# A change to a kernel

A Trainium2 kernel in raw Bass. Each change is traced through the code before it is run; then its result is given, and at the end why.

## The inputs

From the reference program:

~~~python
D_MODEL = 2048
BATCH = 1
SEQ = 256
DEPTH = 1
N_META = 16
BLOCK_Q = 128
ROPE_THETA = 500000.0
EPS = 1e-6
N_DIFF_HEADS = 8
DIFF_HEAD_DIM = 64
DIFF_V_DIM = 2 * DIFF_HEAD_DIM
DIFF_ROT_DIM = DIFF_HEAD_DIM // 4
N_FOX_HEADS = 8
FOX_HEAD_DIM = 128
N_BRANCH = 2
DIFF_QK_W = N_DIFF_HEADS * 2 * DIFF_HEAD_DIM
DIFF_V_W = N_DIFF_HEADS * DIFF_V_DIM
FOX_W = N_FOX_HEADS * FOX_HEAD_DIM
W_IN_SPLITS = (DIFF_QK_W, DIFF_QK_W, DIFF_V_W, FOX_W, FOX_W, FOX_W, N_FOX_HEADS, D_MODEL, D_MODEL)
W_IN_COLS = sum(W_IN_SPLITS)
PEER_HEADS = 8
PEER_N_KEYS = 128
PEER_N_EXPERTS = PEER_N_KEYS * PEER_N_KEYS
PEER_KEY_DIM = 128
PEER_HALF = PEER_KEY_DIM // 2
PEER_TOPK = 16
PEER_CHUNK = 128
kernel_name = 'hybrid_diff_fox_peer_meta'
_drawn_inputs = setup_inputs
def setup_inputs(seed: int = 0) -> dict:
    key = jax.random.key(seed)
    ks = jax.random.split(key, 24)
    f32 = jnp.float32
    nrm = lambda k, shape, sc: jax.random.normal(k, shape, f32) * sc
    L_ = DEPTH
    return {
        'x': nrm(ks[0], (BATCH, SEQ, D_MODEL), 1.0),
        'meta_tokens': nrm(ks[1], (N_META, D_MODEL), 1.0),
        'norm_mix_g': 1.0 + nrm(ks[2], (L_, D_MODEL), 0.02),
        'w_in': nrm(ks[3], (L_, D_MODEL, W_IN_COLS), D_MODEL ** -0.5),
        'b_forget': 2.0 + nrm(ks[4], (L_, N_FOX_HEADS), 0.5),
        'b_gate': nrm(ks[5], (L_, N_BRANCH, D_MODEL), 0.02),
        'diff_q_norm_g': 1.0 + nrm(ks[6], (L_, DIFF_HEAD_DIM), 0.02),
        'diff_k_norm_g': 1.0 + nrm(ks[7], (L_, DIFF_HEAD_DIM), 0.02),
        'fox_q_norm_g': 1.0 + nrm(ks[8], (L_, FOX_HEAD_DIM), 0.02),
        'fox_k_norm_g': 1.0 + nrm(ks[9], (L_, FOX_HEAD_DIM), 0.02),
        'lambda_q1': nrm(ks[10], (L_, DIFF_HEAD_DIM), 0.1),
        'lambda_k1': nrm(ks[11], (L_, DIFF_HEAD_DIM), 0.1),
        'lambda_q2': nrm(ks[12], (L_, DIFF_HEAD_DIM), 0.1),
        'lambda_k2': nrm(ks[13], (L_, DIFF_HEAD_DIM), 0.1),
        'diff_subln_g': 1.0 + nrm(ks[14], (L_, DIFF_V_DIM), 0.02),
        'w_branch_diff': nrm(ks[15], (L_, DIFF_V_W, D_MODEL), DIFF_V_W ** -0.5),
        'w_branch_fox': nrm(ks[16], (L_, FOX_W, D_MODEL), FOX_W ** -0.5),
        'w_out': nrm(ks[17], (L_, D_MODEL, D_MODEL), D_MODEL ** -0.5),
        'norm_peer_g': 1.0 + nrm(ks[18], (L_, D_MODEL), 0.02),
        'peer_w_query': nrm(ks[19], (L_, D_MODEL, PEER_HEADS * PEER_KEY_DIM), D_MODEL ** -0.5),
        'peer_sub_keys': nrm(ks[20], (L_, PEER_HEADS, 2, PEER_N_KEYS, PEER_HALF), PEER_HALF ** -0.5),
        'peer_expert_u': nrm(ks[21], (L_, PEER_N_EXPERTS, D_MODEL), D_MODEL ** -0.5),
        'peer_expert_v': nrm(ks[22], (L_, PEER_N_EXPERTS, D_MODEL), PEER_HEADS ** -0.5),
    }
def setup_inputs(seed=0):
    import zlib
    import numpy as np
    out = dict(_drawn_inputs(seed))
    spreads = {}
    factors = {'b_gate': 5.61,
     'diff_q_norm_g': 3.004,
     'diff_k_norm_g': 3.153,
     'fox_q_norm_g': 17.527,
     'fox_k_norm_g': 18.597,
     'lambda_q1': 6.328,
     'diff_subln_g': 9.302,
     'norm_peer_g': 11.389}
    for name, (base, spread) in spreads.items():
        noise = np.random.default_rng([zlib.crc32(name.encode()), seed]).standard_normal(out[name].shape)
        drawn = base * np.exp(spread * noise) if base else spread * noise
        out[name] = __import__('jax').numpy.asarray(drawn.astype(out[name].dtype))
    for name, factor in factors.items():
        out[name] = (out[name] * factor).astype(out[name].dtype)
    return out
~~~

## The kernel

This version passes the check below. Parts that the changes do not touch are left out, as marked.

~~~python
import numpy as np
from contextlib import ExitStack
import concourse.bass as bass
from concourse import mybir
F32 = mybir.dt.float32
F32R = mybir.dt.float32r
U32 = mybir.dt.uint32
BF16 = mybir.dt.bfloat16
ACT = mybir.ActivationFunctionType
ALU = mybir.AluOpType
AX = mybir.AxisListType
ds = bass.ds
P = 128
D = 2048
KC = D // P
META = 16
T = 256
L = META + T
HEADS = 8
PER_HEAD = 10
NK = 128
TOPK = 16
NSEL = HEADS * TOPK
TD = 192
TS = T - TD
# ... lines 26 to 30 left out
HALF = 1024
# ... lines 32 to 34 left out
B_BRANCH, B_OUT, B_QUERY, B_U, B_V = KC, KC, HEADS, NK, NK
F_BRANCH = B_W_IN
F_OUT = F_BRANCH + B_BRANCH
F_QUERY = F_OUT + B_OUT
F_U = F_QUERY + B_QUERY
F_V = F_U + B_U
# ... lines 41 to 57 left out
    at, out = 0, {}
# ... lines 59 to 63 left out
    at, width = columns(CONSTS)
# ... lines 65 to 99 left out
        self.eng, self.sem, self.base, self.n = eng, sem, 0, 0
# ... lines 101 to 115 left out
def hybrid_layer(nc, stream, u_cols, u_rows, v_rows, x_t, params, consts, h1_rows, gates_at, cum_at, out):
    with ExitStack() as ctx:
        def sb(name, cols, dt=F32):
            return ctx.enter_context(nc.sbuf_tensor(name, [P, cols], dt))
        def sem(name):
            return ctx.enter_context(nc.semaphore(name))
        arena = sb("arena", NK * T)
        xr = sb("xr", 2 * KC * L, F32R)
        raw = sb("raw", 4 * HALF)
        whi = sb("whi", 4 * HALF, F32R)
        wlo = sb("wlo", 2 * HALF, F32R)
        small = sb("small", 1472)
        psum = ctx.enter_context(nc.psum_tensor("psum", [P, 8 * 512], F32))
        def bank(b, a=0, w=512):
            return psum[:, b * 512 + a:b * 512 + a + w]
# ... lines 131 to 169 left out
        wf_all = whi[:, HALF:HALF + WF_W * KC].rearrange("p (k c) -> p k c", c=WF_W)
# ... lines 171 to 197 left out
        rows = r_o.again().take(2 * D)
# ... lines 199 to 202 left out
        st = Region(NK * TD - 8 * TD - 4 * HEADS * NK, NK * TD - 8 * TD).take(4 * HEADS * NK).rearrange(
            "p (h b c n) -> p h b c n", h=HEADS, b=2, c=2)
        late = Region(NK * TD - 8 * TD, NK * TD)
# ... lines 206 to 213 left out
        last_chunk = Region(NK * TD - TD, NK * TD)
# ... lines 215 to 231 left out
        top = Region(NK * TD, NK * T)
        got = [top.take(D) for _ in range(RING)]
        acc = got[2]
        x_rows = psum[:, 4 * 512:4 * 512 + D]
        x_twice = h1T[:, 0:KC // 2, :].rearrange("p k t -> p (k t)").rearrange("p (k r t) -> p k r t", r=2, t=TS)
        slots = [raw[:, 0:D], raw[:, D:2 * D], top.take(D)]
        gate_in = [small[:, 2 * n * TD:2 * (n + 1) * TD] for n in range(2)]
# ... lines 239 to 241 left out
        W = arena[:, 0:NK * TD].rearrange("p (c t) -> p c t", c=NK)
        xhi, xlo = (xr[:, n * KC * L:(n + 1) * KC * L].rearrange("p (k t) -> p k t", k=KC) for n in range(2))
        x_both = xr[:, 0:2 * KC * L].rearrange("p (z k t) -> p k z t", z=2, k=KC)
        y_both = xr[:, 0:2 * KC * T].rearrange("p (z k t) -> p k z t", z=2, k=KC)
        yhi, ylo = (xr[:, n * KC * T:(n + 1) * KC * T].rearrange("p (k t) -> p k t", k=KC) for n in range(2))
        z_all = xr[:, 0:2 * KC * T].rearrange("p (z g k t) -> p z k g t", z=2, g=T // TS, k=KC)
        zhi, zlo = (z_all[:, z] for z in range(2))
        z_sparse = xr[:, 0:2 * KC * T].rearrange("p (z g n) -> p z g n", z=2, g=T // TS)[:, :, TD // TS, :]
        lows = [wlo.rearrange("p (z n) -> p z n", z=2), z_sparse]
        W_AT = (2 * KC * T, 0)
        Whi = [xr[:, a:a + TD] for a in W_AT]
# ... lines 253 to 258 stand in the diff
        LO_SPLIT = B_U - 24
        SUMMED = KC - 3
        BEFORE = 12
        def route_at(t, m):
            n = t * 8 + m
            return n * 3 // 4 - BEFORE if t < 2 else 1 + (n - 16) * TURN // 8
        def row_at(n):
            if n < 46:
                return 6 + n * 22 // 5
            if n < ROWS:
                return 207 + (n - 46) * 27 // 10
            return 2 * B_U + 8 + (n - ROWS) * (2 * B_V - 20) // ROWS
# ... lines 271 to 279 left out
        ROUTE_STEPS = {m: [(t, k) for t in range(ROUTES) for k in range(8) if route_at(t, k) == m]
                       for m in range(-BEFORE, 2 * B_U)}
# ... lines 282 to 284 left out
        h1_low, h1_high, res, low_rows = arena[:, D:2 * D], arena[:, 2 * D:3 * D], got[0], got[1]
        U_BANKS = (0, 1, 2, 3)
        def score_bank(h, c):
            return bank(2 + c, h % 2 * 2 * NK, 2 * NK)
        def f(ap):
            return ap.bitcast(F32)
        block_landed = [sem(f"block_landed{s}") for s in range(3)]
        landed = [sem(f"half_landed{s}") for s in range(4)]
        hi_done, lo_done, half_done = sem("hi_done"), sem("lo_done"), sem("half_multiplied")
# ... lines 294 to 325 left out
        acc_in, acc_moved, sparse_out, low_sb, low_products = (
            sem("accumulator_in"), sem("accumulator_moved"), sem("sparse_rows_summed"), sem("low_rows_in_sbuf"),
            sem("low_rows_multiplied"))
        res_sb, last_products = sem("high_rows_in_sbuf"), sem("last_products")
        low_bank_idle, low_residual, residual_in = (
            sem("low_banks_idle"), sem("low_residual_in_psum"), sem("residual_in_psum"))
        scattered = [sem(f"gates_scattered{b}") for b in range(2)]
        first_gates = [sem(f"first_gates_in{n}") for n in range(2)]
        gates_in, scaled = [sem(f"gates_in{n}") for n in range(2)], sem("weights_gated")
        o_ms, o_std_done, heads_normed = sem("head_out_mean_square"), sem("head_out_std"), sem("head_out_normed")
        w_hi, w_lo = sem("expert_weight_hi"), sem("expert_weight_lo")
        rows_back = [sem(f"h1_rows_back{n}") for n in range(2)]
        out_sb, stored = sem("out_in_sbuf"), sem("stored")
        block = ctx.enter_context(nc.Block())
        def hi_half(act, base, k):
            s = k % 4
            act.wait_ge(landed[s], base * 4 + 16 * (k // 4 + 1))
            nc.scalar.activation(whi[:, s * HALF:(s + 1) * HALF], raw[:, s * HALF:(s + 1) * HALF],
                                 ACT.Copy).then_inc(hi_done, 1)
        def lo_half(dve, base, k):
            s = k % 4
            dve.wait_ge(hi_done, base + k + 1)
            nc.vector.tensor_tensor(wlo[:, k % 2 * HALF:(k % 2 + 1) * HALF], raw[:, s * HALF:(s + 1) * HALF],
# ... lines 349 to 371 stand in the diff
                sp.dma_start(xT[:, 4 * n:4 * n + 4, :].rearrange("p k t -> p (k t)"),
                             x_t[:, 4 * n * L:4 * (n + 1) * L]).then_inc(x_loaded[n], 16)
            def load(h, s):
                sp.dma_start(raw[:, s * HALF:(s + 1) * HALF], stream[ds(h, 1), :, :].rearrange("a p n -> (a p) n")
                             ).then_inc(landed[s], 16)
            load_x(0)
            sp.dma_start(p_sb[:, 0:KC], params[:, 0:KC]).then_inc(g_loaded, 16)
            load_x(1)
            load(0, 0)
# ... lines 381 to 384 left out
            sp.dma_start(c_sb[:, 0:FIRST_CONSTS], consts[:, 0:FIRST_CONSTS]).then_inc(first_loaded, 16)
            load(3, 3)
            sp.dma_start(p_sb[:, KC:], params[:, KC:]).then_inc(params_loaded, 16)
            sp.dma_start(c_sb[:, FIRST_CONSTS:], consts[:, FIRST_CONSTS:]).then_inc(loaded, 16)
            with sp.Fori(0, F_U // 2 - 1) as i:
                for s in range(4):
                    sp.wait_ge(lo_done, i * 4 + (s + 1))
                    load(i * 4 + (4 + s), s)
            def load_block(b):
                sp.dma_start(slots[b % 3], u_blocks[b] if b < B_U else v_blocks[b - B_U]).then_inc(block_landed[b % 3], 16)
            def load_gates(p):
                sp.dma_start(gate_in[p % 2], gates_at[:, 2 * p:2 * p + 2, :].rearrange("p c t -> p (c t)")
                             ).then_inc(gates_in[p % 2], 16)
            def move_picks(h):
                sp.wait_ge(picked[1], h + 1)
                if h > 1:
                    sp.wait_ge(moved[h % 2], 64 * (h // 2))
                at = slice(h * NS, (h + 1) * NS)
                for dst, side in ((dense, 0), (sparse, 1)):
                    for j in range(2):
                        sp.dma_start(dst[j * TS:(j + 1) * TS, :, at],
                                     mixed[h][side * TS:(side + 1) * TS, :, j * NS:(j + 1) * NS]).then_inc(moved[h % 2], 16)
            for s in range(4):
                n = 2 * F_U - 4 + s
                sp.wait_ge(lo_done, n + 1)
# ... lines 410 to 412 left out
            sp.wait_ge(x_rows_ps, 1)
            load_block(2)
            for n in range(B_U + B_V - 3):
                sp.wait_ge(lo_done, 2 * F_U + 2 * n + 2)
                load_block(n + 3)
                for h in range(HEADS):
                    if h and n == (route_at(2 * h, 7) + 5) // 2:
                        move_picks(h)
                c = n - B_U
# ... lines 422 to 428 stand in the diff
                if c % 2 == 0 and 0 <= c < B_V - 4:
                    sp.wait_ge(scaled, c + 2)
                    load_gates(c // 2 + 2)
# ... lines 432 to 440 stand in the diff
        def _(pe):
            mm = nc.tensor.matmul
            def mul_half(base, k, acc, hi, lo, start, stop, split={}):
                s = k % 4
                pe.wait_ge(hi_done, base + k + 1)
                for c in range(8):
                    if c in split:
                        pe.wait_ge(split_lo, split[c])
                    w = whi[:, s * HALF + c * P:s * HALF + (c + 1) * P]
                    mm(acc, w, hi[c], start=start and c == 0, stop=False)
                    mm(acc, w, lo[c], start=False, stop=False)
                pe.wait_ge(lo_done, base + k + 1)
                s = k % 2
                for c in range(8):
                    last = mm(acc, wlo[:, s * HALF + c * P:s * HALF + (c + 1) * P], hi[c],
                              start=False, stop=stop and c == 7)
                last.then_inc(half_done, 1)
            def pair_half(base, k, b, both, hi, start, stop, split={}):
                s = k % 4
                pe.wait_ge(hi_done, base + k + 1)
                for c in range(8):
                    if c in split:
                        pe.wait_ge(split_lo, split[c])
                    mm(bank(b), whi[:, s * HALF + c * P:s * HALF + (c + 1) * P], both[c], start=start and c == 0, stop=False)
                pe.wait_ge(lo_done, base + k + 1)
                s = k % 2
                for c in range(8):
                    last = mm(bank(b, 0, T), wlo[:, s * HALF + c * P:s * HALF + (c + 1) * P], hi[c],
                              start=False, stop=stop and c == 7)
                last.then_inc(half_done, 1)
            def pair_block(base, k, b_free, b, both, hi, split=None):
                pe.wait_ge(bank_free, b_free)
                first, second = {}, {}
                if split is not None:
                    first, second = ({a - c: split + n + 1 for n, (a, _) in enumerate(PIECES) if c <= a < c + 8}
# ... lines 476 to 478 left out
            def mul_block(base, k, b_free, acc, hi, lo, split=None):
                pe.wait_ge(bank_free, b_free)
                first, second = {}, {}
                if split is not None:
                    first, second = ({a - c: split + n + 1 for n, (a, b) in enumerate(PIECES) if c <= a < c + 8}
# ... lines 484 to 489 left out
            for k in range(16):
                mm(bank(5, 0, P), blank, blank, start=True, stop=True)
            def factor_and_forget():
                pe.wait_ge(wf_rest, 1)
                for k in range(KC):
                    if k == KC // 2:
                        pe.wait_ge(first_loaded, 16)
                        pe.wait_ge(sums_done, 1)
                        for n in range(4):
                            last = mm(bank(7, 0, L), C["mean2048"], x_sq[:, 0, n, :], start=n == 0, stop=n == 3)
                        last.then_inc(ms_done, 1)
                    mm(psum[0:WF_W, 6 * 512:6 * 512 + L], wf_all[:, k, :], xhi[:, k, :], start=k == 0, stop=k == KC - 1,
                       skip_group_check=True)
                    last = mm(psum[0:HEADS, 6 * 512:6 * 512 + L], wf_hi[:, k, :], xlo[:, k, :], start=False, stop=k == KC - 1,
                              skip_group_check=True)
# ... lines 505 to 512 left out
            def head(i, first):
                for p in range(PER_HEAD):
# ... lines 515 to 521 left out
                    if p == 2:
                        pe.wait_ge(squared, i * 4 + 2)
                        pe.wait_ge(o_ready, i * 2 + 1)
                        mm(bank(2, 0, T), C["mean64"], sq("dq"), start=True, stop=True)
                        mm(bank(3, 0, L), C["mean64"], sq("dk"), start=True, stop=True).then_inc(head_ms, 1)
                    if p == 4:
                        pe.wait_ge(squared, i * 4 + 4)
                        mm(bank(2, T, T), C["mean128"], sq("fq"), start=True, stop=True)
                        mm(bank(4, 0, L), C["mean128"], sq("fk"), start=True, stop=True).then_inc(head_ms, 1)
# ... lines 531 to 551 left out
                    if p in (7, 8):
                        j, b = p - 7, (3, 4)[p - 7]
                        pe.wait_ge(prob_ready, i * 2 + j + 1)
                        src = prob[0 if j == 0 else 2]
# ... lines 556 to 564 left out
                    if p in (8, 9):
# ... lines 566 to 569 left out
                        if j:
                            mm(bank(7, 0, T), C["mean128"], o_sq, start=True, stop=True).then_inc(o_ms, 1)
# ... lines 572 to 612 left out
            def head_scores(h):
# ... lines 614 to 616 left out
                for b in range(2):
                    for c in range(2):
                        r = slice(64 * c, 64 * c + 64)
                        last = mm(score_bank(h, c)[:, b * NK:(b + 1) * NK], qT[r, h, b * P:(b + 1) * P],
# ... lines 621 to 633 left out
            def low(q, c):
                return lows[q % 2][:, c // 8, c % 8 * P:(c % 8 + 1) * P]
            def expert_block(base, b, q):
                hi_w, at = whi[:, q % 2 * D:(q % 2 + 1) * D], U_BANKS[q]
# ... lines 638 to 641 left out
                pe.wait_ge(hi_done, base * 2 + 2 * b + 2)
                for c in range(KC):
                    mm(bank(at, 0, 2 * TD), hi_w[:, c * P:(c + 1) * P], z_all[:, :, c, 0:TD // TS, :], start=c == 0, stop=False)
                pe.wait_ge(lo_done, base * 2 + 2 * b + 1)
                for c in range(KC):
                    if c == KC // 2:
                        pe.wait_ge(lo_done, base * 2 + 2 * b + 2)
                    last = mm(bank(at, 0, TD), low(q, c), zhi[:, c, 0:TD // TS, :], start=False, stop=c == KC - 1)
                last.then_inc(half_done, 2)
            for b in range(4):
                expert_block(F_U, b, b)
                if b == 0:
                    head_scores(HEADS - 1)
            with pe.Fori(0, B_U // 4 - 1) as i:
                for q in range(4):
                    expert_block(i * 4 + F_U, 4 + q, q)
            def value_block(base, c, first, idle=None, residual=None):
                q = c % 2
                hi_w = whi[:, q * D:(q + 1) * D]
                def part(b, j, at, weights, low_part, begin, end):
                    for n in range(2):
                        src = lows[q][:, j, n * 512:(n + 1) * 512] if low_part else hi_w[:, (2 * j + n) * 512:(2 * j + n + 1) * 512]
                        last = mm(at[:, (b * 4 + j * 2 + n) * 512:(b * 4 + j * 2 + n + 1) * 512], weights, src,
                                  start=begin, stop=end, skip_group_check=True)
                    return last
                pe.wait_ge(w_hi, base + c + 1)
                pe.wait_ge(hi_done, base * 2 + 2 * F_V + 2 * c + 2)
                if first:
                    pe.wait_ge(bank_free, F_V)
                part(0, 0, psum, Whi[q][:, 0:P], False, first, False)
                if first:
                    pe.wait_ge(bank_free, 2 + F_V)
                part(0, 1, psum, Whi[q][:, 0:P], False, first, False)
                pe.wait_ge(w_lo, base + c + 1)
                if first:
                    pe.wait_ge(row_used, ROWS)
                if residual is None:
                    for j in range(2):
                        part(0, j, psum, Wlo[q][:, 0:P], False, False, False)
                        part(1, j, psum, Wboth[q], False, first, False)
                else:
                    part(0, 0, psum, Wlo[q][:, 0:P], False, False, False)
                    part(0, 1, psum, Wlo[q][:, 0:P], False, False, False)
                    part(1, 1 - residual, psum, Wboth[q], False, False, False)
                    pe.wait_ge(low_residual, residual + 1)
                    part(1, residual, psum, Wboth[q], False, False, False)
                pe.wait_ge(lo_done, base * 2 + 2 * F_V + 2 * c + 2)
                for j in range(2):
                    last = part(1, j, psum[0:TS, :], Whi[q][:, P:TD], True, False, True)
                    if j == idle:
                        last.then_inc(low_bank_idle, 1)
                for j in range(2):
# ... lines 694 to 727 stand in the diff
            ch = Chain(act, act_s)
            eps = C["eps"]
            act.nop().then_inc(bank_free, 2)
            act.nop().then_inc(o_ready, 1)
            act.wait_ge(blank_set, 1)
            A(scal[:, 9:10], blank[:, 0:1], ACT.Identity)
            act.wait_ge(g_loaded, 16)
            for n, (a, b) in enumerate(PIECES):
                act.wait_ge(x_loaded[a // 4], 16)
# ... lines 737 to 749 left out
            act.wait_ge(half_done, 2)
            A(wf_hi, wf, ACT.Copy)
            A(wf_pad.rearrange("p k (r h) -> p k r h", h=HEADS), spread(wf.unsqueeze(2), 2, WF_LO // HEADS - 1),
              ACT.Copy).then_inc(wf_split, 1)
# ... lines 754 to 759 left out
            def forget_gates():
                A(fg[3][0:HEADS, :], psum[WF_LO:WF_W, 6 * 512:6 * 512 + L], ACT.Copy).then_inc(forget_low, 1)
# ... lines 762 to 768 left out
            def head(i, first):
                for p in range(PER_HEAD):
                    if p == 9:
                        act.wait_ge(half_done, i * 20 + 2 * p + 1)
                        hi_half(act, i * 20, 2 * p + 4)
                        A(sm[:, 18:19], C["eps"], ACT.Sqrt)
                    act.wait_ge(half_done, i * 20 + 2 * p + 2)
                    if p in (0, 2):
                        at, n = QK_AT[names[p]]
                        A(qk_raw[:, at:at + n], bank(p % 2, T, T), ACT.Copy).then_inc(low_copied, 1)
                    elif p > 5:
                        g = i * 4 + (p - 6)
                        A(gates[:, ds(g, 1), :].rearrange("p a t -> p (a t)"), bank(p % 2, T, T), ACT.Copy
# ... lines 782 to 803 left out
                    if p == 4:
                        act.wait_ge(head_normed, i * 2 + 1)
                        for a, b in ((0, 32), (32, 0), (64, 96), (96, 64)):
                            last = A(rope_a[a:a + 32, :], qk[b:b + 32, 0:T + L], ACT.Copy)
# ... lines 808 to 816 left out
                    if p in (5, 6):
# ... lines 818 to 820 left out
                        A(v[j][:, 0:2 * P], bank(b, 0, 2 * P), ACT.Copy).then_inc(v_ready, 1)
# ... lines 822 to 828 left out
                    if p in (8, 9):
# ... lines 830 to 833 left out
                        A(oT[:, ds(i, 1), j, :].rearrange("p a t -> p (a t)"), bank(2, j * T, T),
                          ACT.Copy).then_inc(o_ready, 1)
# ... lines 836 to 839 left out
            for a, b in PIECES:
                if a == HEADS:
                    act.wait_ge(heads_normed, HEADS)
                A(yhi[:, a:b, :], oT[:, a % HEADS:a % HEADS + b - a, 0 if a >= HEADS else 1, :],
                  ACT.Copy).then_inc(split_hi, 1)
# ... lines 845 to 849 left out
            def branch_low(i, m):
                q, j = m // 2, m % 2
                act.wait_ge(bank_free, i * 2 + (F_BRANCH + q + 2))
                A(br[j], bank(2 * (1 - j) + q, T, T), ACT.Copy).then_inc(low_copied, 1)
            def branch_hi(i, m):
                act.wait_ge(half_done, i * 4 + (2 * F_BRANCH + m + 1))
# ... lines 856 to 868 left out
            for a, b in PIECES:
                if a == HEADS:
                    act.wait_ge(half_done, 2 * F_OUT)
                    branch_low(last, 3)
                act.wait_ge(bank_free, 2 + F_BRANCH + b)
                A(yhi[:, a:b, :], merged[:, a:b, :], ACT.Copy).then_inc(split_hi, 1)
            hi_half(act, last * 4 + 2 * F_BRANCH, 7)
            A(scal[:, 8:9], C["one"][:, 0:1], ACT.Sqrt)
            with act.Fori(0, B_OUT // 2) as i:
                for q in range(2):
                    for j in range(2):
                        act.wait_ge(half_done, i * 4 + (2 * F_OUT + 2 * q + j + 1))
# ... lines 881 to 888 left out
            A(rows[:, D + HALF:2 * D], bank(0, 0, HALF), ACT.Copy).then_inc(rows_act, 1)
            for a, b in PIECES:
                act.wait_ge(normed, b)
                A(zhi[:, a:b], h2[:, a:b, :].rearrange("p k (g t) -> p k g t", t=TS), ACT.Copy).then_inc(split_hi, 1)
            act.wait_ge(rows_ps, 3)
            A(rows[:, 0:D], bank(2, 0, D), ACT.Copy)
            A(rows[:, D:D + HALF], bank(6, 0, HALF), ACT.Copy).then_inc(rows_act, 1)
# ... lines 896 to 898 left out
            A(x_twice, spread(h2[:, :, TD:T].unsqueeze(2), 2, 2), ACT.Copy).then_inc(x_doubled, 1)
            def head_scores(h):
# ... lines 901 to 905 left out
                for c in range(2):
                    last = A(st[:, h, :, c, :], score_bank(h, c).rearrange("p (b n) -> p b n", b=2), ACT.Copy)
                last.then_inc(scores_sb, 1)
            def route_scores(t):
                act.wait_ge(scores_sb, t // 2 + 1)
                act.wait_ge(sc_taken, t + 1)
                A(sc, st[:, t // 2, 1 - t % 2, :, :], ACT.Copy).then_inc(sc_ready, 1)
# ... lines 913 to 915 left out
            for q in range(B_QUERY):
                act.wait_ge(half_done, 2 * F_QUERY + 2 * q + 2)
                A(qT[:, q, :], bank(q % 2, T, T), ACT.Copy).then_inc(low_copied, 1)
# ... lines 919 to 933 left out
            def gelu(n):
                act.wait_ge(bank_free, F_U + n + 3)
# ... lines 936 to 942 left out
            def weight_hi(chunk, q):
                act.wait_ge(scaled, chunk + 1)
                A(Whi[q], one_weight(chunk), ACT.Copy)
                A(Wagain[q], one_weight(chunk)[:, P:TD], ACT.Copy).then_inc(w_hi, 1)
            for n in range(B_U):
                if n == B_U - 1:
                    weight_hi(0, 0)
                act.wait_ge(half_done, 2 * F_U + 2 * n + 2)
                if n == 0:
                    head_scores(HEADS - 1)
                if n == B_U - 1:
                    act.wait_ge(scattered[0], 16 * TOPK * (HEADS - 2))
                A(one_weight(n), bank(U_BANKS[n % 4], TD, TD), ACT.Copy).then_inc(low_part, 1)
                hi_block(act, n + 2)
                if n:
                    gelu(n - 1)
                route_helps(n)
                if n == B_U - 1:
                    gelu(n)
            weight_hi(1, 1)
# ... lines 963 to 969 stand in the diff
            act.wait_ge(row_used, 2 * ROWS)
            for j in range(2):
                act.wait_ge(low_products, j + 1)
                A(low_rows[0:TS, j * HALF:(j + 1) * HALF], psum[TS:P, 2048 + j * HALF:2048 + (j + 1) * HALF],
                  ACT.Copy).then_inc(low_sb, 1)
# ... lines 975 to 984 stand in the diff
            nc.gpsimd.memset(zeros, 0.0).then_inc(zero_set, 1)
            pool.wait_ge(cum_done, 1)
            pool.dma_start(cum_at, fg[2][0:HEADS, :]).then_inc(cum_stored, 16)
            pool.wait_ge(cum_stored, 16)
            def load_keys(a, b):
                pool.dma_start(cum_keys[:, a * L:b * L], cum_at[a:b, :].rearrange("h t -> (h t)").unsqueeze(0)
                               .broadcast_to([P, (b - a) * L])).then_inc(cum_moved, 16)
            load_keys(0, 1)
# ... lines 993 to 996 left out
            def mask_head(h):
                pool.wait_ge(masked, 3 * h)
                for n, keys in enumerate(KEYS):
                    at = slice(n * KEYS[0], n * KEYS[0] + keys)
                    nc.gpsimd.tensor_tensor(fox_mask[:, at], C["mask"][:, at], cum_keys[:, h * L:h * L + keys],
                                            ALU.subtract).then_inc(mask_keys, 1)
                for n, keys in enumerate(KEYS):
                    at = slice(n * KEYS[0], n * KEYS[0] + keys)
                    pool.wait_ge(mask_keys, 2 * h + n + 1)
                    last = nc.gpsimd.tensor_scalar(fox_mask[:, at], fox_mask[:, at],
                                                   cum_queries[:, n * HEADS + h:n * HEADS + h + 1], None, ALU.add)
# ... lines 1008 to 1014 left out
            width = NK * TD // HEADS
# ... lines 1016 to 1036 left out
            def scatter(b, at, gate):
                pool.indirect_dma_start(every, bass.IndirectOffsetOnAxis(at.bitcast(U32), 0), gate, None,
                                        compute_op=ALU.add).then_inc(scattered[b], 16)
# ... lines 1040 to 1053 left out
            for m in range(-BEFORE, 2 * B_U):
# ... lines 1055 to 1074 left out
        def _(dve):
# ... lines 1076 to 1092 left out
            def square_sum():
                square_pair(2)
                V.tensor_tensor(x_sq[:, 0], x_sq[:, 0], x_sq[:, 2], ALU.add).then_inc(sums_done, 1)
                dve.wait_ge(wf_split, 1)
                V.tensor_tensor(wf_lo, wf, f(wf_hi), ALU.subtract).then_inc(wf_rest, 1)
# ... lines 1098 to 1120 left out
            def forget_sums():
# ... lines 1122 to 1129 left out
                V.tensor_tensor_scan(e_, C["one"][0:HEADS, :].broadcast_to([HEADS, L]), z, 0.0, ALU.mult,
                                     ALU.add).then_inc(cum_done, 1)
                dve.wait_ge(padding_set, 1)
            def head(i, first):
# ... lines 1134 to 1145 left out
                def evict(p):
                    if p in PAIRS:
# ... lines 1148 to 1153 left out
                        V.tensor_tensor(into, bank(p % 2, 0, T), into, ALU.add).then_inc(bank_free, 1)
# ... lines 1155 to 1161 left out
                for p in range(PER_HEAD):
                    for j in range(2):
                        dve.wait_ge(half_done, i * 20 + 2 * p + j + 1)
# ... lines 1165 to 1188 left out
                        if (p, j) == (4, 1):
# ... lines 1190 to 1193 left out
                            V.tensor_tensor(qk[:, 0:T + L], rope_b, rope_a, ALU.add).then_inc(roped, 1)
# ... lines 1195 to 1250 left out
            def piece_lo(src, n, count):
                a, b = PIECES[n]
                dve.wait_ge(split_hi, count + n + 1)
                V.tensor_tensor(ylo[:, a:b, :], src, f(yhi[:, a:b, :]), ALU.subtract).then_inc(split_lo, 1)
# ... lines 1255 to 1257 left out
            def merge_product(i, q, j):
                dve.wait_ge(half_done, i * 4 + (2 * F_BRANCH + 2 * q + j + 1))
# ... lines 1260 to 1267 left out
            def merge_sum(i, q):
                V.tensor_tensor(merged[:, ds(i * 2 + q, 1), :].rearrange("p a t -> p (a t)"), br[0], br[1],
                                ALU.add).then_inc(bank_free, 1)
# ... lines 1271 to 1291 left out
            for k in range(KC):
                q = k % 2
                dve.wait_ge(half_done, 2 * F_OUT + 2 * k + 1)
                lo_half(dve, 2 * F_OUT, 2 * k + 2)
                dve.wait_ge(half_done, 2 * F_OUT + 2 * k + 2)
                ch.link(V.tensor_tensor(h1T[:, k, :], bank(q, T, T), xT[:, k, META:L], ALU.add))
                V.tensor_tensor(h1T[:, k, :], bank(q, 0, T), h1T[:, k, :], ALU.add).then_inc(bank_free, 1)
# ... lines 1299 to 1308 left out
            def h2_lo(n):
                a, b = PIECES[n]
                dve.wait_ge(split_hi, 15 + n + 1)
                V.tensor_tensor(zlo[:, a:b], h2[:, a:b, :].rearrange("p k (g t) -> p k g t", t=TS), f(zhi[:, a:b]),
                                ALU.subtract).then_inc(split_lo, 1)
# ... lines 1314 to 1325 left out
            def route(t, m):
# ... lines 1327 to 1341 left out
                if m == 3:
# ... lines 1343 to 1345 left out
                    ch.link(V.tensor_tensor(cand.rearrange("p (a b) -> p a b", a=TOPK),
                                            spread(vals[:, 0, :].unsqueeze(2), 2, TOPK),
                                            spread(vals[:, 1, :].unsqueeze(1), 1, TOPK), ALU.add), True)
# ... lines 1349 to 1362 left out
                if m == 7:
                    ch.link(V.tensor_tensor(eq, eq, spread(idxs.unsqueeze(1), 1, TOPK), ALU.mult))
                    ch.link(V.tensor_reduce(index, eq.rearrange("p k c m -> p k (c m)"), AX.X, ALU.add))
                    at = mixed[h][:, 0, :] if b else pick_at[h]
                    V.tensor_scalar(at.bitcast(U32), index, token[b], None, ALU.add)
# ... lines 1368 to 1372 left out
            def row_product(n):
# ... lines 1374 to 1377 left out
                V.tensor_tensor_reduce(out=got[s], in0=x_rows, in1=got[s], scale=1.0, scalar=0.0, op0=ALU.mult,
                                       op1=ALU.add, accum_out=dots[:, n:n + 1]).then_inc(row_used, 1)
            def row_sum(n):
                s, k = row_buffer(n), n - ROWS
                if k == 0:
                    dve.wait_ge(row_used, ROWS)
                    V.memset(acc[0:TS, :], 0.0).then_inc(acc_zero, 1)
# ... lines 1385 to 1390 left out
                V.scalar_tensor_tensor(acc, got[s], dots[:, k:k + 1], acc, ALU.mult, ALU.add).then_inc(row_used, 1)
# ... lines 1392 to 1403 left out
            for k in range(2 * B_QUERY):
                dve.wait_ge(half_done, 2 * F_QUERY + k + 1)
                lo_half(dve, 2 * F_QUERY, k + 2)
                if k % 2:
                    q = k // 2
                    dve.wait_ge(low_copied, HEADS * len(PAIRS) + 2 * B_BRANCH + q + 1)
                    V.tensor_tensor(qT[:, q, :], bank(q % 2, 0, T), qT[:, q, :], ALU.add).then_inc(bank_free, 1)
                step(k - 2 * B_QUERY)
            def gate_weights(chunk):
# ... lines 1413 to 1417 left out
                V.tensor_tensor(W[:, chunk, :], W[:, chunk, :], gate_in[n][:, q * TD:(q + 1) * TD], ALU.mult).then_inc(scaled, 1)
            def weight_lo(chunk):
                q = chunk % 2
                dve.wait_ge(w_hi, chunk + 1)
                V.tensor_tensor(Wlo[q], W[:, chunk, :], f(Whi[q]), ALU.subtract).then_inc(w_lo, 1)
            def expert_sum(n):
                dve.wait_ge(half_done, 2 * F_U + 2 * n + 2)
                dve.wait_ge(low_part, n + 1)
                V.tensor_tensor(W[:, n, :], bank(U_BANKS[n % 4], 0, TD), W[:, n, :], ALU.add).then_inc(bank_free, 1)
            for n in range(B_U):
                if n:
                    expert_sum(n - 1)
                step(2 * n)
                step(2 * n + 1)
                if n < B_U - 1:
                    lo_block(dve, n + 1)
                if n == B_U - 2:
                    gate_weights(0)
            weight_lo(0)
# ... lines 1437 to 1470 stand in the diff
    cuts = np.cumsum([0, n, n, n, n, n, n, HEADS, D, D])
    dq, dk, dv, fq, fk, fv, wf, ga, gb = (w_in[:, a:b] for a, b in zip(cuts[:-1], cuts[1:]))
    gate_cols = np.concatenate([ga, gb], 1)
    half = np.r_[0:8, 16:40, 8:16, 40:64]
    turned = np.r_[half, 64 + half]
    dq, dk = (w.reshape(D, HEADS, P)[:, :, turned].reshape(D, n) for w in (dq, dk))
    order = []
    for h in range(HEADS):
        s = slice(h * P, (h + 1) * P)
# ... lines 1480 to 1482 left out
    first = cols.reshape(KC, P, F_U, P).transpose(2, 1, 0, 3).reshape(F_U, P, D)
    u = inputs["peer_expert_u"][0].reshape(P, NK, KC, P).transpose(1, 3, 2, 0).reshape(B_U, P, D)
    u_rows, v_rows = (np.ascontiguousarray(inputs[n][0].reshape(P, NK, D).transpose(1, 0, 2).reshape(NK * P, D))
                      for n in ("peer_expert_u", "peer_expert_v"))
    stream = np.empty((F_U + 2, 2, P, HALF), np.float32)
    for at, part in ((0, first), (F_U, u[0:2])):
        stream[at:at + len(part)] = part.reshape(len(part), P, 2, HALF).transpose(0, 2, 1, 3)
    stream = stream.reshape(2 * F_U + 4, P, HALF)
    tokens = np.concatenate([inputs["meta_tokens"], inputs["x"][0]], 0)
    x_t = np.ascontiguousarray(tokens.T.reshape(KC, P, L).transpose(1, 0, 2).reshape(P, KC * L))
    at, width = columns(PARAMS)
# ... lines 1494 to 1500 left out
    put("g_dq", np.tile(inputs["diff_q_norm_g"][0][half], 2)[:, None])
    put("g_dk", np.tile(inputs["diff_k_norm_g"][0][half], 2)[:, None])
# ... lines 1503 to 1510 left out
    return {"stream": stream, "u_cols": u.reshape(NK * P, D), "u_rows": u_rows, "v_rows": v_rows, "x_t": x_t, "params": params, "consts": shape_constants()}
def kernel(**inputs):
# ... lines 1513 to 1518 left out
    h1_rows = nc.dram_tensor("h1_rows", (P, 2 * D), F32, kind="Internal").ap()
    gates_at = nc.dram_tensor("gates", (P, NK, TD), F32, kind="Internal").ap()
    cum_at = nc.dram_tensor("cum_logf", (HEADS, L), F32, kind="Internal").ap()
    out = nc.dram_tensor("out", (T, D), F32, kind="ExternalOutput").ap()
    hybrid_layer(nc, aps["stream"], aps["u_cols"], aps["u_rows"], aps["v_rows"], aps["x_t"], aps["params"], aps["consts"], h1_rows, gates_at, cum_at, out)
    r = run_bass_kernel_spmd(nc, [arrays], core_ids=[0])
    return r.results[0]["out"].reshape(1, T, D)
~~~

## The check

Each version is built for the chip and then run in the instruction-level simulator with its race detector on. The run must end, and the outputs must be finite and agree with the reference within bounds. A version can fail by a data race, a semaphore race, a deadlock, NaN or inf, wrong values, a read of memory that it has not written, or a refusal by the build. The simulator fills memory that was never written with NaN and refuses most reads of bytes that still belong to an earlier tile. The race detector takes semaphore waits and drains, with what follows from them, as order. Queue order serves between TensorE's matmuls and transposes, except in the row-tile case below; on another engine it does not order a compute instruction's write after an earlier compute instruction's read, whatever the distance. It also counts as data races, when nothing orders them, two engines on one PSUM bank and 32-partition quadrant, reads included; two matmuls from different row tiles of one tiling mode into one bank and quadrant; and two Pool instructions in which different Q7 cores both read or both write the same 16 partitions, the cores being counted from each operand's start partition. A wait on an engine's compute instruction covers its earlier compute instructions. Most reads of SBUF or PSUM bytes last written under another tensor's name are refused, padding included.

## Change 1, to the kernel above

~~~diff
--- before.py
+++ after.py
@@ -253,6 +253,7 @@
         Wlo = [xr[:, a + TD:a + 2 * TD] for a in W_AT]
         Wagain = [xr[:, a + 2 * TD:a + 2 * TD + TS] for a in W_AT]
         Wboth = [xr[:, a + TD + P:a + 2 * TD + TS] for a in W_AT]
+        last_hi, last_lo = (xr[:, n * KC * T + 512:n * KC * T + 512 + D] for n in range(2))
         u_blocks, v_blocks = (t.rearrange("(c p) n -> c p n", p=P) for t in (u_cols, v_rows))
         TURN = 15
         ROUTES = 2 * HEADS
@@ -349,23 +350,26 @@
                                     f(whi[:, s * HALF:(s + 1) * HALF]), ALU.subtract).then_inc(lo_done, 1)
         def hi_block(act, b):
             act.wait_ge(block_landed[b % 3], 16 * (b // 3 + (b % 3 == 2)))
-            parts = 2 if b == B_U + B_V - 1 else 1
-            for z in range(parts):
-                at = slice(z * HALF, D if parts == 1 else (z + 1) * HALF)
-                nc.scalar.activation(whi[:, b % 2 * D + at.start:b % 2 * D + at.stop], slots[b % 3][:, at],
-                                     ACT.Copy).then_inc(hi_done, 2 // parts)
+            nc.scalar.activation(whi[:, b % 2 * D:(b % 2 + 1) * D], slots[b % 3], ACT.Copy).then_inc(hi_done, 2)
         def lo_block(dve, b):
-            split = LO_SPLIT <= b < B_U or b == B_U + B_V - 1
-            dve.wait_ge(hi_done, 2 * F_U + 2 * b + (1 if b == B_U + B_V - 1 else 2))
+            split = LO_SPLIT <= b < B_U
+            dve.wait_ge(hi_done, 2 * F_U + 2 * b + 2)
             dve.wait_ge(half_done, 2 * F_U + 2 * b - 2)
             halves = [t.rearrange("p (z n) -> p z n", z=2) for t in (slots[b % 3], f(whi[:, b % 2 * D:(b % 2 + 1) * D]))]
             if split:
                 for z in range(2):
-                    if z:
-                        dve.wait_ge(hi_done, 2 * F_U + 2 * b + 2)
                     nc.vector.tensor_tensor(lows[b % 2][:, z], *(t[:, z] for t in halves), ALU.subtract).then_inc(lo_done, 1)
             else:
                 nc.vector.tensor_tensor(lows[b % 2], *halves, ALU.subtract).then_inc(lo_done, 2)
+        B_LAST = B_U + B_V - 1
+        def last_hi_half(act, z):
+            act.wait_ge(block_landed[B_LAST % 3], 16 * (B_LAST // 3 + (B_LAST % 3 == 2)))
+            nc.scalar.activation(last_hi[:, z * HALF:(z + 1) * HALF], slots[B_LAST % 3][:, z * HALF:(z + 1) * HALF],
+                                 ACT.Copy).then_inc(hi_done, 1)
+        def last_lo_half(dve, z):
+            at = slice(z * HALF, (z + 1) * HALF)
+            dve.wait_ge(hi_done, 2 * F_U + 2 * B_LAST + z + 1)
+            nc.vector.tensor_tensor(last_lo[:, at], slots[B_LAST % 3][:, at], f(last_hi[:, at]), ALU.subtract).then_inc(lo_done, 1)
         @block.sync
         def _(sp):
             def load_x(n):
@@ -422,7 +426,7 @@
                 if c == 1:
                     sp.wait_ge(row_used, ROWS)
                     sp.dma_start(acc[TS:P, :], h1_rows[TS:P, D:2 * D]).then_inc(acc_in, 16)
-                if c == B_V - 7:
+                if c == B_V - 8:
                     sp.wait_ge(row_used, 2 * ROWS)
                     sp.dma_start(res[TS:P, :], acc[0:TS, :]).then_inc(acc_moved, 16)
                     sp.dma_start(h1_high[0:TS, :], h1_rows[0:TS, D:2 * D]).then_inc(rows_back[1], 16)
@@ -432,9 +436,18 @@
             sp.dma_start(h1_low, h1_rows[:, 0:D]).then_inc(rows_back[0], 16)
             sp.wait_ge(sparse_out, 1)
             sp.dma_start(out[TD:T, :], res[TS:P, :]).then_inc(stored, 16)
-            for n in range(4):
+            def store_bank(n):
                 sp.wait_ge(out_sb, n + 1)
                 sp.dma_start(out[0:P, n * 512:(n + 1) * 512], arena[:, n * 512:(n + 1) * 512]).then_inc(stored, 16)
+            def store_low(j):
+                half = slice(j * HALF, (j + 1) * HALF)
+                sp.wait_ge(res_sb, j + 1)
+                sp.dma_start(out[P:TD, half], res[0:TS, half]).then_inc(stored, 16)
+            store_low(0)
+            store_bank(0)
+            store_low(1)
+            store_bank(1)
+            store_bank(2)
             sp.wait_ge(stored, 16 * 7)
             sp.wait_ge(rows_out, 16)
         @block.tensor
@@ -694,34 +707,42 @@
                     part(0, j, psum, Whi[q][:, 0:P], True, False, True).then_inc(half_done, 1)
             value_block(0, 0, True)
             value_block(0, 1, False)
-            with pe.Fori(0, B_V // 2 - 3) as i:
+            with pe.Fori(0, B_V // 2 - 4) as i:
                 for q in range(2):
                     value_block(i * 2, 2 + q, False)
-            value_block(0, B_V - 4, False, idle=0)
-            value_block(0, B_V - 3, False, idle=1, residual=0)
-            value_block(0, B_V - 2, False, residual=1)
-            def last_value_block(c):
-                q = c % 2
-                hi_w = [whi[:, q * D + n * 512:q * D + (n + 1) * 512] for n in range(4)]
-                lo_w = [lows[q][:, n // 2, n % 2 * 512:(n % 2 + 1) * 512] for n in range(4)]
+            value_block(0, B_V - 6, False)
+            value_block(0, B_V - 5, False, idle=0)
+            value_block(0, B_V - 4, False, idle=1, residual=0)
+            value_block(0, B_V - 3, False, residual=1)
+            last_two = (B_V - 2, B_V - 1)
+            hi_w = [[t[:, n * 512:(n + 1) * 512] for n in range(4)] for t in (whi[:, 0:D], last_hi)]
+            lo_w = [[lows[0][:, n // 2, n % 2 * 512:(n % 2 + 1) * 512] for n in range(4)],
+                    [last_lo[:, n * 512:(n + 1) * 512] for n in range(4)]]
+            def add(at, weights, src, last=False):
+                return mm(at, weights, src, start=False, stop=last, skip_group_check=True)
+            def lower_rows(q, j):
+                c = last_two[q]
+                pe.wait_ge(hi_done, 2 * F_V + 2 * c + (j + 1 if q else 2))
+                for n in (2 * j, 2 * j + 1):
+                    add(bank(4 + n), Wboth[q], hi_w[q][n])
+                pe.wait_ge(lo_done, 2 * F_V + 2 * c + (j + 1 if q else 2))
+                for n in (2 * j, 2 * j + 1):
+                    last = add(psum[0:TS, (4 + n) * 512:(5 + n) * 512], Whi[q][:, P:TD], lo_w[q][n], q == 1)
+                return last
+            for q, c in enumerate(last_two):
                 pe.wait_ge(w_hi, c + 1)
-                pe.wait_ge(hi_done, 2 * F_V + 2 * c + 2)
                 pe.wait_ge(w_lo, c + 1)
-                for n in range(4):
-                    mm(bank(4 + n), Wboth[q], hi_w[n], start=False, stop=False, skip_group_check=True)
-                pe.wait_ge(lo_done, 2 * F_V + 2 * c + 2)
-                for n in range(4):
-                    last = mm(psum[0:TS, (4 + n) * 512:(5 + n) * 512], Whi[q][:, P:TD], lo_w[n], start=False, stop=True,
-                              skip_group_check=True)
-                    if n % 2:
+                for j in range(2):
+                    last = lower_rows(q, j)
+                    if q:
                         last.then_inc(low_products, 1)
-                for n in range(4):
-                    pe.wait_ge(residual_in, n + 1)
-                    mm(bank(n), Whi[q][:, 0:P], hi_w[n], start=False, stop=False, skip_group_check=True)
-                    mm(bank(n), Wlo[q][:, 0:P], hi_w[n], start=False, stop=False, skip_group_check=True)
-                    mm(bank(n), Whi[q][:, 0:P], lo_w[n], start=False, stop=True,
-                       skip_group_check=True).then_inc(last_products, 1)
-            last_value_block(B_V - 1)
+            for n in range(4):
+                pe.wait_ge(residual_in, n + 1)
+                for q in range(2):
+                    add(bank(n), Whi[q][:, 0:P], hi_w[q][n])
+                    add(bank(n), Wlo[q][:, 0:P], hi_w[q][n])
+                    last = add(bank(n), Whi[q][:, 0:P], lo_w[q][n], q == 1)
+                last.then_inc(last_products, 1)
         @block.scalar
         def _(act):
             A = nc.scalar.activation
@@ -963,7 +984,10 @@
             for c in range(B_V - 2):
                 act.wait_ge(half_done, 2 * F_V + 2 * c + 2)
                 weight_hi(c + 2, c % 2)
-                hi_block(act, B_U + c + 2)
+                if c < B_V - 3:
+                    hi_block(act, B_U + c + 2)
+                if c >= B_V - 4:
+                    last_hi_half(act, c - B_V + 4)
                 if c == 0:
                     act.wait_ge(row_used, ROWS)
                     A(dots, dots, ACT.Gelu).then_inc(dots_act, 1)
@@ -975,10 +999,8 @@
             for n in range(4):
                 act.wait_ge(last_products, n + 1)
                 A(arena[:, n * 512:(n + 1) * 512], bank(n), ACT.Copy).then_inc(out_sb, 1)
-                if n % 2:
-                    act.wait_ge(res_sb, n // 2 + 1)
-                    act.dma_start(out[P:TD, n // 2 * HALF:(n // 2 + 1) * HALF],
-                                  res[0:TS, n // 2 * HALF:(n // 2 + 1) * HALF]).then_inc(stored, 16)
+            act.wait_ge(out_sb, 4)
+            act.dma_start(out[0:P, 3 * 512:], arena[:, 3 * 512:4 * 512]).then_inc(stored, 16)
         @block.gpsimd
         def _(pool):
             nc.gpsimd.memset(padded, 0.0).then_inc(padding_set, 1)
@@ -1437,34 +1459,45 @@
             expert_sum(B_U - 1)
             lo_block(dve, B_U)
             gate_weights(1)
+            def bank_residual(n):
+                dve.wait_ge(rows_back[0], 16)
+                dve.wait_ge(half_done, 2 * F_V + 2 * (B_V - 3) + n // 2 + 1)
+                V.tensor_tensor(bank(n), bank(n), h1_low[:, n * 512:(n + 1) * 512], ALU.add).then_inc(residual_in, 1)
             for c in range(B_V):
                 n = B_U + c
                 step(2 * n)
                 if c < B_V - 2:
                     gate_weights(c + 2)
                 step(2 * n + 1)
+                if c == B_V - 2:
+                    bank_residual(0)
                 if c < B_V - 1:
                     weight_lo(c + 1)
+                if c < B_V - 2:
                     lo_block(dve, n + 1)
-                if c in (B_V - 4, B_V - 3):
-                    half = slice((c - B_V + 4) * HALF, (c - B_V + 5) * HALF)
+                if c == B_V - 2:
+                    for z in range(2):
+                        last_lo_half(dve, z)
+                if c in (B_V - 5, B_V - 4):
+                    half = slice((c - B_V + 5) * HALF, (c - B_V + 6) * HALF)
                     rows_at = psum[0:TS, 2048 + half.start:2048 + half.stop]
                     dve.wait_ge(rows_back[1], 16)
-                    dve.wait_ge(low_bank_idle, c - B_V + 5)
+                    dve.wait_ge(low_bank_idle, c - B_V + 6)
                     V.tensor_tensor(rows_at, rows_at, h1_high[0:TS, half], ALU.add).then_inc(low_residual, 1)
-                if c == B_V - 5:
+                if c == B_V - 6:
                     dve.wait_ge(acc_moved, 16)
                     V.tensor_tensor(res[TS:P, :], res[TS:P, :], acc[TS:P, :], ALU.add).then_inc(sparse_out, 1)
-            dve.wait_ge(rows_back[0], 16)
-            for n in range(4):
-                dve.wait_ge(half_done, 2 * F_V + 2 * (B_V - 2) + n // 2 + 1)
-                V.tensor_tensor(bank(n), bank(n), h1_low[:, n * 512:(n + 1) * 512], ALU.add).then_inc(residual_in, 1)
-            for j in range(2):
+            def low_rows_out(j):
                 half = slice(j * HALF, (j + 1) * HALF)
                 dve.wait_ge(low_products, j + 1)
                 dve.wait_ge(low_sb, j + 1)
                 V.tensor_tensor(res[0:TS, half], psum[0:TS, 2048 + half.start:2048 + half.stop], low_rows[0:TS, half],
                                 ALU.add).then_inc(res_sb, 1)
+            bank_residual(1)
+            low_rows_out(0)
+            bank_residual(2)
+            low_rows_out(1)
+            bank_residual(3)
 def lay_out(inputs):
     w_in = inputs["w_in"][0]
     n = HEADS * P
~~~

### Trace

Step 1. The hunks, in order.
- `last_hi`, `last_lo`: new F32R views of `xr`, 2048 columns each.
- `hi_block`/`lo_block` lose the last-block case. `last_hi_half`/`last_lo_half` are new, on `hi_done`, `lo_done`, `block_landed[0]`.
- SP: the accumulator move goes from c = 121 to c = 120. The final stores are reordered and bank 3 leaves SP.
- PE: the Fori is one trip shorter and value blocks 122 to 125 are peeled. Blocks 126 and 127 are fused on banks 4-7, then banks 0-3.
- ACT: `last_hi_half` at c = 124 and 125, `hi_block` only for c < 125. The final stores become one DMA of bank 3.
- DVE: `bank_residual`, `last_lo_half` and `low_rows_out` are interleaved, and three c constants drop by one.

Step 2. Do the new views hit live bytes? KC*T = 4096, so `last_hi` is xr 512..2560 and `last_lo` is 4608..6656, inside 8704 columns. `W_AT = (2 * KC * T, 0)` puts slot 0 at 8192..8640 and slot 1 at 0..448. `z_sparse` takes g = 3 of 4 groups of 1024: 3072..4096 and 7168..8192. All are disjoint. The old contents there are zhi/zlo groups 0-2, last read by `expert_block`. ACT writes `last_hi` at c = 124 after `act.wait_ge(half_done, 2 * F_V + 2 * c + 2)`, which follows every expert block. DVE's older reads through `f(zhi...)` end in `split_lo`; the PE lines that await it for the query blocks are left out, but `mul_half` shows the pattern. DVE writes `last_lo` after `hi_done` from ACT, which inherits that order. The name is `xr` throughout, and each half of both views is written in full before PE reads that half.

Step 3. Do the hi counts hold? Block 254 is done by `hi_block` at c = 124 (B_U+126), adding 2 and reaching 2F_V+254. Then `last_hi_half(0)` gives 2F_V+255, and at c = 125 `last_hi_half(1)` gives 2F_V+256. DVE awaits `2 * F_U + 2 * B_LAST + z + 1` = 2F_V+255 and 2F_V+256. PE for q = 1 awaits 2F_V+254+j+1, the same numbers. Slot 255 % 3 = 0 awaits 16*85; loads into slot 0 are b = 3, 6, ..., 255, which is 85 loads. Load 255 waits for lo of block 252, done at DVE c = 123, so ACT at c = 124 is not in a cycle with it.

Step 4. Lo counts. DVE runs `lo_block(dve, n + 1)` for c up to 125, so block 254 is the last, reaching 2F_V+254. It awaits half_done 2F_U+506 = 2F_V+250, the end of value block 124, the earlier reader of `wlo`. At c = 126 the two `last_lo_half` calls give 2F_V+255 and 2F_V+256. `lower_rows` awaits 2F_V+254 for q = 0 and +j+1 for q = 1. Operands also match: 254 is even, so `whi[:, 0:D]` and `lows[0]`; block 255 is in the new views.

Step 5. PE trips. `Fori(0, B_V // 2 - 4)` has 60 trips: i = 0 covers 2 and 3, i = 30 covers 62 and 63, i = 59 covers 120 and 121. Then 122, 123 (idle 0), 124 (idle 1, residual 0), 125 (residual 1), and the fused 126 and 127. No chunk is skipped or doubled. half_done now ends at 2F_V+252. Remaining waits: ACT c = 125 needs 2F_V+252, `bank_residual` needs 2F_V+250+n//2+1 ≤ 2F_V+252, and `lo_block(254)` needs less. None asks for the removed increments of block 126.

Step 6. Low-bank residual handshake. DVE at c = 123 awaits `low_bank_idle` 1, raised in block 123 after its last write to banks 4-5. Block 123 needs `w_lo` 124 and lo of block B_U+123, both made at DVE c = 122. Block 124 does `part(1, 1 - residual, ...)` on banks 6-7, then awaits `low_residual` 1 before banks 4-5. It raises idle 2 after banks 6-7. DVE c = 124 adds there, and block 125 awaits `low_residual` 2 before those banks. No cycle, and no two engines share a bank.

Step 7. Is the h1_high row data ready, and does the earlier move deadlock? SP at c = 120 (n = 248) issues `load_block(251)` first, then awaits row_used 2*ROWS. The value of ROWS is left out; the 64 tokens stand twice over 128 partitions, which suggests 64. With that, the last row is at step 264 + 63*236//64 = 496, DVE c = 120. With 128 it would be step 498, c = 121. DVE up to there needs blocks through 250 and gate pairs through 61 (loaded at SP c = 118), all issued already. DVE at c = 122 awaits `acc_moved`; its own lo of block 251 was loaded before SP's wait. Gate pair 62 follows once SP is released. Closed either way.

Step 8. `bank_residual(0)` at c = 126. `rows_back[0]` comes from the SP DMA after its loop, whose last wait is lo of block 252, DVE c = 123. half_done 2F_V+251 is the j = 0 final part of block 125, after which banks 0-1 have no PE write until `pe.wait_ge(residual_in, n + 1)`. Banks 2 and 3 await 2F_V+252. The PSUM page says collisions go by bank and quadrant: DVE on bank 0 meets PE only on banks 2-7. The operands are one PSUM and one SBUF input, legal for VectorE.

Step 9. Does the tail interlock? DVE: residual 1, `low_rows_out(0)` (needs low_products 1 and low_sb 1), residual 2, `low_rows_out(1)`, residual 3. PE finishes all lower rows for q = 0 and q = 1 without `residual_in`; it needs only w_lo 128 and lo halves from DVE c = 126. ACT, after its loop, awaits low_products and makes low_sb without any late DVE output. So residual 2 and 3 arrive, and PE's `last_products` follow. ACT reads banks 4-5 rows 64-127 while PE is on 6-7; DVE reads those banks after `low_sb`, so ACT has ended.

Step 10. Are the sums complete? For each of q = 0, 1: Wboth times hi and Whi[P:TD] times lo on banks 4-7; Whi·hi, Wlo·hi, Whi·lo on banks 0-3, all with start=False. That is the product list of `value_block`. The residual lies in PSUM before the last adds; the PSUM page says VectorE writes leave the has_written bits alone, and they are set by earlier blocks, so the matmuls accumulate onto it.

Step 11. Is a DVE write left against its own earlier read? `res[0:TS, half]` overwrites a gather buffer that `row_sum` read. ACT awaits `row_used, 2 * ROWS` before `low_sb`, and DVE awaits `low_sb`. The chain closes it. Slot 0 of raw is not reloaded after block 255.

Step 12. Stores. Sparse rows 1, `store_low` 2, `store_bank` 0-2 is 3, ACT's bank 3 is 1: 7 in all, meeting `stored, 16 * 7`. Only the total is awaited, so mixing queues does no harm. ACT's own `act.wait_ge(out_sb, 4)` covers its last copy before the DMA; `out[0:P, 1536:]` is 512 wide, as is the source. SP's order of waits feeds no other engine.

Step 13. Weighing. No fault was found. The riskiest access is the early write of `last_hi` and `last_lo` into `xr` while value blocks still run. It is closed by disjoint columns (512 starts past 448, 2560 ends before 3072) and by ACT's `half_done` wait. Left-out lines could hold another user of those columns, which is the residual risk. The forecast is that the version passes.

Verdict before the run: it passes the check (chance of passing: 88 in 100).

### Result

The version passed the check. It also gave the right result on a Trainium2 chip.

## Why change 1 passed

A near version failed with a data race:

~~~text
PsumBankConflict: PSUM bank conflict (core 0): Activation READ(psum) and the earlier DVE READ(psum) both use PSUM bank 3, partitions 0-31, and nothing orders them: the earlier instruction is DVE instruction #2279 and engine Activation is only synchronized with DVE instructions through #2278.
Prior Instruction I-10761 : DVE TensorCopy wait:S[last_products]>=4 out=[dt.float32@arena_set+1792:[[32768, 128], [1, 256]]] in=[dt.float32@psum_set+1792:[[4096, 128], [1, 256]]]  update:S[last_half_in_sbuf]++1
[cut]
~~~

From that version to this one (the hunks that bear on the fault; 3 others are left out):

~~~diff
--- before.py
+++ after.py
@@ -1002,8 +999,7 @@
             for n in range(4):
                 act.wait_ge(last_products, n + 1)
-                w = 256 if n == 3 else 512
-                A(arena[:, n * 512:n * 512 + w], bank(n, 0, w), ACT.Copy).then_inc(out_sb, 1)
+                A(arena[:, n * 512:(n + 1) * 512], bank(n), ACT.Copy).then_inc(out_sb, 1)
             act.wait_ge(out_sb, 4)
-            act.dma_start(out[0:P, 3 * 512:3 * 512 + 256], arena[:, 3 * 512:3 * 512 + 256]).then_inc(stored, 16)
+            act.dma_start(out[0:P, 3 * 512:], arena[:, 3 * 512:4 * 512]).then_inc(stored, 16)
         @block.gpsimd
         def _(pool):
@@ -1503,6 +1499,4 @@
             low_rows_out(1)
             bank_residual(3)
-            dve.wait_ge(last_products, 4)
-            V.tensor_copy(arena[:, 3 * 512 + 256:4 * 512], bank(3, 256, 256)).then_inc(half_sb, 1)
 def lay_out(inputs):
     w_in = inputs["w_in"][0]
~~~

The tightest place is the tail on banks 0-3, where DVE adds the residual, PE adds the last products and ACT evacuates, each bank passing between engines. `pe.wait_ge(residual_in, n + 1)` puts PE after DVE. `act.wait_ge(last_products, n + 1)` then puts ACT after both. After `bank_residual(3)` DVE has no further access to bank 3, so ACT reads it alone in `A(arena[:, n * 512:(n + 1) * 512], bank(n), ACT.Copy)`.

The near version split that evacuation. ACT took `bank(n, 0, w)` with w = 256, and DVE took `bank(3, 256, 256)` after its own `dve.wait_ge(last_products, 4)`. Both reads hung on one PE increment and nothing ordered them.

The message names DVE #2279, a TensorCopy waiting on `S[last_products]>=4`, with ACT synchronized only through #2278. #2278 is likely `bank_residual(3)`, reached through `residual_in` and PE. The ACT instruction is cut from the message; it is likely the n = 3 copy.

The deciding rule is on the skill's PSUM page and in the message: two engines on one bank and 32-partition quadrant collide, read against read and disjoint columns included. The page measured that pairing as an error on trn2. The near version on a chip: not run.

The trace in hindsight. The forecast was right. Steps 8 and 9 carried it: residual waits at 2F_V+251 and 2F_V+252, DVE's tail order without a cycle, and ACT's reads of banks 4-7 closed by `low_sb`. They never state who reads banks 0-3 at the end, though step 9's chain from residual to `last_products` implies that order; the near version broke exactly there. Step 2 left PE's wait on `split_lo` for the query blocks to left-out lines, and step 7 guessed ROWS as 64 but also tried 128. In the simulator the pass settles both doubts for this version, as well as the doubt in step 13 about another user of the `xr` columns.

To carry over. When the evacuation of a PSUM bank is divided or moved between ScalarE and VectorE, check that one engine's read of each bank and quadrant is ordered after the other's; a shared wait on the same matmul increment does not order them, even for disjoint columns.
